# A change to a kernel

A Trainium2 kernel in raw Bass. Each change is traced through the code before it is run; then its result is given, and at the end why.

## The inputs

From the reference program:

~~~python
D_MODEL = 1024
BATCH = 1
SEQ = 256
DEPTH = 2
DEC_BATCH = 8
DEC_SEQ = 8
PAST_LEN = 1024
PAGE_SIZE = 128
F32 = jnp.float32
RMS_EPS = 1e-6
CONV_WIDTH = 4
SSD_HEADS = 8
SSD_HEAD_DIM = 64
SSD_INNER = SSD_HEADS * SSD_HEAD_DIM
SSD_GROUPS = 2
SSD_STATE = 64
SSD_CONV_DIM = SSD_INNER + 2 * SSD_GROUPS * SSD_STATE
SSD_CHUNK = 64
HG_HEADS = 4
HG_KEY = 128
HG_VAL = 128
HG_INNER = HG_HEADS * HG_VAL
HG_CHUNK = 16
MLA_HEADS = 8
MLA_Q_LORA = 256
MLA_KV_LORA = 256
MLA_NOPE = 64
MLA_ROPE = 32
MLA_V = 64
MLA_INNER = MLA_HEADS * MLA_V
ROPE_THETA = 10000.0
Q_BLOCK = 128
LRU_WIDTH = 512
LRU_BLOCKS = 8
LRU_BLOCK_DIM = LRU_WIDTH // LRU_BLOCKS
LRU_C = 8.0
N_BRANCH = 4
BRANCH_WIDTH = 512
IN_SIZES = (SSD_INNER, SSD_CONV_DIM, SSD_HEADS,
            HG_HEADS * HG_KEY, HG_HEADS * HG_KEY, HG_INNER, HG_INNER,
            MLA_Q_LORA, MLA_KV_LORA, MLA_ROPE,
            LRU_WIDTH, LRU_WIDTH,
            N_BRANCH * D_MODEL)
D_IN = sum(IN_SIZES)
MOE_GROUPS = 4
~~~

The reference program's inputs, by name, type and shape:

~~~text
x_prompt: float32 [1, 256, 1024]
x_sample: float32 [8, 8, 1024]
c_prompt: float32 [1, 1024]
c_sample: float32 [8, 1024]
cache_kv_latent: float32 [2, 80, 128, 256]
cache_k_rope: float32 [2, 80, 128, 32]
state_ssm: float32 [2, 8, 8, 64, 64]
state_ssm_conv: float32 [2, 8, 3, 768]
state_hgrn: float32 [2, 8, 4, 128, 128]
state_lru: float32 [2, 8, 512]
state_lru_conv: float32 [2, 8, 3, 512]
page_table: int32 [8, 8]
norm1_g: float32 [2, 1024]
norm2_g: float32 [2, 1024]
w_mod: float32 [2, 1024, 6144]
b_mod: float32 [2, 6144]
w_in: float32 [2, 1024, 9000]
ssd_conv_w: float32 [2, 4, 768]
ssd_conv_b: float32 [2, 768]
ssd_dt_bias: float32 [2, 8]
ssd_a_log: float32 [2, 8]
ssd_d: float32 [2, 8]
ssd_norm_g: float32 [2, 512]
hg_lb_raw: float32 [2, 512]
hg_norm_g: float32 [2, 128]
mla_q_norm_g: float32 [2, 256]
mla_w_uq: float32 [2, 256, 768]
mla_kv_norm_g: float32 [2, 256]
mla_w_ukv: float32 [2, 256, 1024]
lru_conv_w: float32 [2, 4, 512]
lru_conv_b: float32 [2, 512]
lru_w_r: float32 [2, 8, 64, 64]
lru_b_r: float32 [2, 512]
lru_w_i: float32 [2, 8, 64, 64]
lru_b_i: float32 [2, 512]
lru_a: float32 [2, 512]
w_branch: float32 [2, 4, 512, 1024]
w_out: float32 [2, 1024, 1024]
moe_w_grp: float32 [2, 1024, 4]
moe_b_grp: float32 [2, 4]
moe_w_rt: float32 [2, 1024, 32]
moe_b_rt: float32 [2, 32]
moe_w_gate: float32 [2, 32, 1024, 256]
moe_w_up: float32 [2, 32, 1024, 256]
moe_w_down: float32 [2, 32, 256, 1024]
final_norm_g: float32 [1024]
~~~

## The kernel

This version passes the check below. Parts that the changes do not touch are left out, as marked.

~~~python
from contextlib import ExitStack
import concourse.bass as bass
import numpy as np
from concourse import mybir
ALU = mybir.AluOpType
ACT = mybir.ActivationFunctionType
AX = mybir.AxisListType
F32 = mybir.dt.float32
I32 = mybir.dt.int32
U32 = mybir.dt.uint32
P = 128
DEPTH, D, SEQ, NB, TS = 2, 1024, 256, 8, 8
NSAMP = NB * TS
T = SEQ + NSAMP
KD = D // P
NREQ = 1 + NB
PAST, PAGE = 1024, 128
NPAGE = PAST // PAGE
KEY_ROW = 256 + 32
EPS = 1e-6
NH, HD, NST = 8, 64, 64
HG_LEVELS = (2, 4, 8, 16, 32, 64, 128, 256)
MH, NOPE, ROPE = 8, 64, 32
ATT_SCALE = float((NOPE + ROPE) ** -0.5)
# ... lines 25 to 30 stand in the diff
XBC0, LX0, HF0, Z0, HQ0, HI0, HG0, QD0, KVD0, LY0, GL0 = 0, 6, 10, 14, 18, 22, 26, 30, 32, 34, 38
NPROJ = 70
NDENSE = 40
SUM = 6
C_N1, C_N2, C_BMOD, C_CW, C_CB, C_SSDN, C_HG0, C_HG1, C_SEL, C_HGN, C_QN, C_KVN, C_BR, C_BI, C_LA, C_DSK, C_DTB, C_ALOG = (
    0, 8, 16, 64, 104, 114, 118, 122, 126, 127, 128, 130, 132, 136, 140, 144, 148, 149)
NCOLS = 150
class Chain:
    def __init__(self, sem):
        self.sem, self.n = sem, 0
    def link(self, eng, ins):
        self.n += 1
        ins.then_inc(self.sem, 1)
        eng.wait_ge(self.sem, self.n)
# ... lines 45 to 55 left out
    return K.nc.scalar.activation(out, total, ACT.Sqrt, bias=K.eps[:, 0:1], scale=1.0 / n)
def prompt(ap):
    return ap[:, :, 0:SEQ]
def sample(ap):
    return ap[:, :, SEQ:T].rearrange("p k (b t) -> p k b t", t=TS)
def mod_product(K, pe, bank, silu_c, panel, first, last):
    for q in range(4):
        mm = pe.matmul(K.ps[32 * q:32 * q + NREQ, bank, :], silu_c, panel[:, q * 512:(q + 1) * 512], start=first, stop=last)
# ... lines 64 to 66 left out
def mod_rows(K, dst, bank, part):
    for q in range(4):
        ins = K.nc.vector.tensor_copy(dst[32 * q:32 * q + NREQ, part, :], K.ps[32 * q:32 * q + NREQ, bank, :])
    return ins
def mod_rows_on_scalar(K, dst, bank):
    for q in range(4):
        ins = K.nc.scalar.copy(dst[32 * q:32 * q + NREQ, 0, :], K.ps[32 * q:32 * q + NREQ, bank, :])
# ... lines 74 to 76 left out
        mm = pe.transpose(K.ps[:, bank, m * P:(m + 1) * P], rows[:, part, m * P:(m + 1) * P], K.ident[:, :])
    return mm
def mod_add_bias(K, bank, i):
    return K.nc.vector.tensor_tensor(
        K.mod[:, 16 * i:16 * i + 16, :].rearrange("p (q m) r -> p q m r", q=4),
        K.ps[:, bank, :].rearrange("p (m q r) -> p q m r", m=4, q=4)[:, :, :, 0:NREQ],
        K.cols[:, C_BMOD + 16 * i:C_BMOD + 16 * i + 16].rearrange("p (q m) -> p q m", q=4).unsqueeze(3
                                                                 ).to_broadcast([P, 4, 4, NREQ]), ALU.add)
def norm_gain(K, n, c):
# ... lines 86 to 96 stand in the diff
    def __init__(self, K, l, win):
        self.K, self.l, self.win, self.done, self.copied, self.loaded = K, l, win, 0, 0, IN_SLOTS
    def load_tile(self, sp, i):
        n = self.FIRST + i
        sp.dma_start(self.win[:, n % IN_SLOTS], self.K.d["w_in"][self.l, n:n + 1].rearrange("o p k n -> p (o k) n")
# ... lines 102 to 108 stand in the diff
            sp.wait_ge(self.K.lsem("fl_done"), self.loaded - IN_SLOTS + 1)
            self.load_tile(sp, self.loaded)
            self.loaded += 1
    def products(self, pe, count):
        K = self.K
        for _ in range(min(count, self.TILES * KD - self.done)):
            i, k = self.done // KD, self.done % KD
            j = (self.FIRST + i) % IN_SLOTS
            if k == 0:
                pe.wait_ge(K.lsem(f"fl_loaded{j}"), 16 * (i // IN_SLOTS + 1))
                if i >= 2:
                    pe.wait_ge(K.lsem(f"fl_copied{i % 2}"), i // 2)
            mm = pe.matmul(K.ps[:, self.BANKS[i % 2], 0:T], self.win[:, j, k, :], K.h[:, k, :], start=(k == 0), stop=(k == KD - 1))
            if k == KD - 1:
                mm.then_inc(K.lsem("fl_done"), 1)
            self.done += 1
# ... lines 125 to 127 left out
    def copy(self, act, count=1):
        K = self.K
        for _ in range(count):
            i = self.copied
            act.wait_ge(K.lsem("fl_done"), i + 1)
            K.nc.scalar.copy(K.proj[:, self.FIRST + i, :], K.ps[:, self.BANKS[i % 2], 0:T]).then_inc(K.lsem(f"fl_copied{i % 2}"), 1)
            self.copied += 1
# ... lines 135 to 137 left out
def keep_warm(K, pe, bank, count):
    for _ in range(count):
        pe.matmul(K.ps[:, bank, 0:T], K.ones[:, :], K.causal[:, 0:T], start=True, stop=True)
def sum_over_partitions(K, pe, out, tiles, start=True):
    for n, tile in enumerate(tiles):
        mm = pe.matmul(out, K.ones[:, :], tile, start=(n == 0), stop=(n == len(tiles) - 1))
    return mm
def normalise_on_scalar(K, act, n, tag, scaled=False):
    s = K.sem
    for k in range(KD):
        if not scaled:
            act.wait_ge(s(tag + "_scaled"), k // 2 + 1)
        K.nc.scalar.activation(K.h[:, k, 0:SEQ], K.h[:, k, 0:SEQ], ACT.Identity, scale=K.gain[:, n, k, 0:1],
                               bias=K.mod[:, 24 * n + k, 0:1]).then_inc(s(tag + "_prompt"), 1)
def normalise_on_vector(K, dve, link, n, tag, rstd=None):
    v, s = K.nc.vector, K.sem
    def scale(i):
        v.tensor_tensor(K.h[:, 2 * i:2 * i + 2, :], K.x[:, 2 * i:2 * i + 2, :],
                        rstd.unsqueeze(1).to_broadcast([P, 2, T]), ALU.mult).then_inc(s(tag + "_scaled"), 1)
# ... lines 157 to 172 left out
def router_norm_stage(K, R, wb):
    nc, s = K.nc, K.sem
    with K.tile("n2_rstd_row", [P, T], F32) as rstd, nc.Block(no_gpsimd_drain=True) as block:
        @block.scalar
        def _(act):
            act.wait_ge(s("n2_added"), 1)
            root_of_mean(K, rstd[:, :], K.ps[:, 0, 0:T], D).then_inc(s("n2_root"), 1)
            normalise_on_scalar(K, act, 1, "n2")
        @block.vector
        def _(dve):
            v, link = nc.vector, lambda ins: K.vc.link(dve, ins)
            dve.wait_ge(s("n2_root"), 1)
            link(v.reciprocal(rstd[:, :], rstd[:, :]))
            normalise_on_vector(K, dve, link, 1, "n2", rstd[:, :])
# ... lines 187 to 206 left out
def final_norm_stage(K):
    nc, s = K.nc, K.sem
    rstd = end_rstd(K)
    with nc.Block(no_gpsimd_drain=True) as block:
        @block.vector
        def _(dve):
            v = nc.vector
            for k in range(KD):
                ins = v.scalar_tensor_tensor(out=K.h[:, k, :], in0=K.x[:, k, :], scalar=K.fin[:, k:k + 1], in1=rstd,
                                             op0=ALU.mult, op1=ALU.mult)
                if k % 4 == 3:
                    ins.then_inc(s("nf_ready"), 1)
        @block.sync
        def _(sp):
            for i in range(2):
# ... lines 222 to 235 stand in the diff
        @block.sync
        def _(sp):
# ... lines 238 to 257 stand in the diff
                             ).then_inc(K.lsem("h_stored"), 16)
        @block.tensor
        def _(pe):
            def late_mod(k):
                for n in range(2):
                    pe.wait_ge(s(f"late_loaded{n}"), k * 16 + 16)
# ... lines 264 to 376 stand in the diff
    act.wait_ge(s("dt_copied"), 1)
    link(a.activation(dtt[:, 0, :], K.dt[:, :], ACT.Identity, bias=K.cols[0:NH, C_DTB:C_DTB + 1]))
    link(a.activation(dtt[:, 1, :], dtt[:, 0, :], ACT.Abs))
# ... lines 380 to 386 stand in the diff
    link(v.tensor_scalar(dtt[:, 2, :], K.dt[:, :], K.acol[:, 0:1], -1.0, ALU.mult, ALU.mult))
    link(v.tensor_tensor_scan(K.acs[0:NH, :], K.keep[0:NH, :], dtt[:, 2, :], 0.0, ALU.mult, ALU.add))
    v.tensor_tensor(dtt[:, 0, 0:SEQ], K.acs[0:NH, SEQ - 1:SEQ].to_broadcast([NH, SEQ]), K.acs[0:NH, 0:SEQ], ALU.subtract)
# ... lines 390 to 436 stand in the diff
            flat[:, 2048:4096].rearrange("p (q b n) -> p q b n", q=4, b=NB))
def ssd_stage(K, l, F):
    nc, s = K.nc, K.sem
    REG = ((0, P, 0, SEQ, 0), (P, P, P, P, SEQ), (SEQ, NSAMP, SEQ, NSAMP, SEQ + P))
    SC = SEQ + P + NSAMP
    ACS_BANKS = (4, 5, 0)
    with ExitStack() as e:
        sb = lambda n, sh: e.enter_context(K.tile("t_" + n, sh, F32))
        xT, bT, rT = sb("ssd_xT", [P, 3, 512]), sb("ssd_bT", [P, 3, P]), sb("ssd_rT", [P, 3, 3, NH])
# ... lines 446 to 448 left out
        E, M = sb("ssd_E", [P, 2, SC]), sb("ssd_M", [P, 4, SC])
        h0T, h0 = ssd_states(K)
        hout = sb("ssd_hout", [P, 4, NREQ, NST])
# ... lines 452 to 457 left out
        block = e.enter_context(nc.Block(no_gpsimd_drain=True))
        XB, BB, CB = K.proj[:, XBC0:XBC0 + 4], K.proj[:, XBC0 + 4], K.proj[:, XBC0 + 5]
        @block.sync
        def _(sp):
            F.load(sp, 6)
            sp.wait_ge(s("ssd_state_used"), 2)
            sp.dma_start(K.d["o_ssm"][l], hout[:, :, :, :]).then_inc(s("ssm_stored"), 16)
            F.load(sp, 2)
            sp.wait_ge(s("ssm_stored"), 16)
        @block.tensor
        def _(pe):
            for r, (s0, n, _, _, _) in enumerate(REG):
# ... lines 470 to 472 left out
                for q, row in enumerate((K.acs[0:NH, :], K.dt, K.wend)):
                    c0 = 3 * P + (r * 3 + q) * NH
# ... lines 475 to 490 left out
            for n in range(2):
                for j in range(4):
                    for g in range(2):
                        half = slice(64 * g, 64 * g + 64)
# ... lines 495 to 528 left out
            for g in range(2):
# ... lines 530 to 532 left out
                for q in range(2):
                    for j in range(2):
                        own, c0 = slice(32 * j, 32 * j + 32), (2 * g + q) * P
# ... lines 536 to 543 left out
        def _(dve):
# ... lines 545 to 558 left out
            dve.sem_inc(s("ssd_tm_read"), 1)
# ... lines 560 to 575 left out
            dve.sem_inc(s("ssd_cbm"), 1)
# ... lines 577 to 632 left out
        def _(act):
            a = nc.scalar
            a.copy(K.acs[32:32 + NH, :], K.acs[0:NH, :]).then_inc(s("acs_twice"), 1)
            a.activation(zs, K.proj[:, Z0:Z0 + 4, :], ACT.Silu).then_inc(s("ssd_zs"), 1)
            act.wait_ge(s("ssd_acspair"), 1)
            a.activation(ep[:, :, :].rearrange("p q t -> p (q t)"), K.ps[:, 3, 0:4 * NSAMP], ACT.Exp).then_inc(s("ssd_ep"), 1)
            act.wait_ge(s("ssd_carried"), 1)
            for g in range(2):
                a.copy(carried[:, g].rearrange("p n c -> p (n c)"), K.ps[:, g, :]).then_inc(s("ssd_carried_copied"), 1)
            F.copy(act)
            for h in range(NH):
                act.wait_ge(s("ssd_seg"), h + 1)
                a.activation(E[:, h % 2, :], E[:, h % 2, :], ACT.Exp).then_inc(s("ssd_E"), 1)
# ... lines 646 to 655 left out
    for r, (s0, n, t0, m, c0) in enumerate(REG):
# ... lines 657 to 660 left out
def hgrn_scores_stage(K, l, G, F):
    nc, s = K.nc, K.sem
    TILES = ((0, P), (P, P), (SEQ, NSAMP))
    with (K.tile("u_hg_D", [P, 3, 4, T], F32) as Dk, K.tile("hg_mask", [P, len(HG_LEVELS) - 1, T], I32) as mask,
# ... lines 665 to 668 left out
        def _(sp):
            sp.dma_start(mask[:, :, :], K.d["k_mask"]).then_inc(s("hg_mask_loaded"), 16)
            F.load(sp, 5)
        def halves(ap, L):
            if L <= TS:
                w = ap.rearrange("p h (n c) -> p (h n) c", c=L)
            else:
                w = ap[:, :, 0:SEQ].rearrange("p h (n c) -> p h n c", c=L)
            if L <= TS:
                return w[:, :, 0:L // 2], w[:, :, L // 2:L], w[:, :, L // 2 - 1:L // 2].to_broadcast([P, 4 * T // L, L // 2])
            return (w[:, :, :, 0:L // 2], w[:, :, :, L // 2:L],
                    w[:, :, :, L // 2 - 1:L // 2].to_broadcast([P, 4, SEQ // L, L // 2]))
# ... lines 681 to 691 left out
        def _(dve):
            v, link = nc.vector, lambda ins: K.vc.link(dve, ins)
            link(v.memset(G.A[:, :, SEQ:T], 0.0))
            def decays(n):
                L = HG_LEVELS[n]
# ... lines 697 to 699 left out
                v.tensor_tensor(d2, b2, ref, ALU.subtract).then_inc(s("hg_seg"), 1)
            def weights(n):
                L = HG_LEVELS[n]
# ... lines 703 to 729 left out
            dve.sem_inc(s("hg_bank_free"), 1)
# ... lines 731 to 738 left out
        def _(act):
            for n, L in enumerate(HG_LEVELS):
                act.wait_ge(s("hg_seg"), n + 1)
                w = Dk[:, n % 3, :, 0:width(L)]
                nc.scalar.activation(w, w, ACT.Exp).then_inc(s("hg_D"), 1)
                if n >= 1:
                    F.copy(act, 2 if n == 1 else n % 2)
        @block.tensor
        def _(pe):
# ... lines 748 to 752 left out
            for n, L in enumerate(HG_LEVELS):
# ... lines 754 to 757 left out
                W = Dk[:, n % 3]
# ... lines 759 to 766 left out
def hgrn_output_stage(K, l, G, F):
    nc, s = K.nc, K.sem
    REG = ((0, P), (P, P), (SEQ, NSAMP))
    with ExitStack() as e:
# ... lines 771 to 777 left out
        block = e.enter_context(nc.Block(no_gpsimd_drain=True))
# ... lines 779 to 795 left out
        def _(dve):
# ... lines 797 to 812 left out
            v.tensor_tensor(kw[:, :, :], kw[:, :, :], G.k[:, :, :], ALU.mult).then_inc(s("hg_kw"), 1)
# ... lines 814 to 818 left out
            for h in range(4):
                if h >= 2:
                    dve.wait_ge(s("hg_state"), h - 1)
                v.tensor_tensor(vm[:, h % 2], vT[0:NSAMP, 2, h].unsqueeze(1).to_broadcast([NSAMP, NB // 2, P]),
                                K.ownb[:, :].unsqueeze(2).to_broadcast([NSAMP, NB // 2, P]), ALU.mult).then_inc(s("hg_vm"), 1)
# ... lines 824 to 838 left out
        def _(act):
# ... lines 840 to 843 left out
            a.activation(be[:, :, :], be[:, :, :], ACT.Exp).then_inc(s("hg_kw_exp"), 1)
            a.activation(K.proj[:, HG0:HG0 + 4, :], K.proj[:, HG0:HG0 + 4, :], ACT.Silu).then_inc(s("hg_silu"), 1)
# ... lines 846 to 862 left out
        def _(pe):
# ... lines 864 to 880 left out
            for h in range(4):
# ... lines 882 to 887 left out
                for b in range(NB):
                    r0, c0 = 32 * (b % 4), P * (b // 4)
# ... lines 890 to 918 left out
def lru_gates_on_scalar(K, act, link, U):
# ... lines 920 to 922 left out
    a.activation(U.soft[:, 1], U.soft[:, 0], ACT.Ln, bias=1.0).then_inc(s("lru_ln"), 1)
    for n in range(8):
        dst, c0, c = (U.r, C_BR, n) if n < 4 else (U.i, C_BI, n - 4)
# ... lines 926 to 928 left out
def lru_decay_on_scalar(K, act, U):
# ... lines 930 to 933 left out
    a.activation(U.r, U.r, ACT.Exp).then_inc(s("lru_a"), 1)
# ... lines 935 to 939 left out
def lru_log_decay(K, dve, link, U):
# ... lines 941 to 946 left out
    v.tensor_tensor(U.r, U.r, U.soft[:, 3].unsqueeze(2).to_broadcast([P, 4, T]), ALU.mult).then_inc(s("lru_loga"), 1)
# ... lines 948 to 982 left out
def mla_project_stage(K, l, A, F):
    nc, s = K.nc, K.sem
    with ExitStack() as e:
# ... lines 986 to 989 left out
        U = Core()
# ... lines 991 to 994 left out
        block = e.enter_context(nc.Block(no_gpsimd_drain=True))
# ... lines 996 to 1171 left out
def mla_prompt_stage(K, l, A, F):
    nc, s = K.nc, K.sem
    flat = K.proj[:, :, :].rearrange("p n t -> p (n t)")
    p_last = flat[:, 0:4 * SEQ].rearrange("p (h k) -> p h k", h=4)
    pT = flat[:, 4 * SEQ:4 * SEQ + 2 * MH * P].rearrange("p (j h q) -> p j h q", j=2, h=MH)
    with (K.tile("pr_stat", [P, 4, 4, 4], F32) as st, K.tile("pr_p", [P, 4, SEQ], F32) as p_first,
# ... lines 1178 to 1202 left out
        def _(sp):
            for g in range(2):
                load_keys(K, sp, l, g, A.pages[0], A.keys)
                load_values(K, sp, l, g, A.pages[0], A.values)
            F.load(sp, 4)
            A.pages[3] = page_numbers(K, sp, 3, slice(0, NPAGE // 2))
        @block.tensor
        def _(pe):
# ... lines 1211 to 1215 left out
            def turn(u):
                n, g, j = TURNS[u]
                pe.wait_ge(s("pr_p"), 2 * n + g + 1)
                if u >= 2:
                    pe.wait_ge(s("pr_pT_copied"), u - 1)
                for h in range(4):
                    mm = pe.transpose(K.ps[:, TURN_BANK[u], h * P:(h + 1) * P], p(n, g)[:, h, j * P:(j + 1) * P], K.ident[:, :])
                mm.then_inc(s("pr_pT"), 1)
# ... lines 1224 to 1281 left out
        def _(act):
            def exp(n, g):
                q = 2 * n + g
                act.wait_ge(s("pr_arg"), q + 1)
                for h in range(4):
                    ins = nc.scalar.activation(p(n, g)[:, h, :], scores(n, g)[:, h, :], ACT.Exp, scale=ATT_SCALE,
                                               bias=st[:, q, 1, h:h + 1], accum_out=st[:, q, 2, h:h + 1])
# ... lines 1289 to 1315 left out
def page_numbers(K, eng, n, columns=slice(0, NPAGE)):
    return [(r, j, eng.value_load(K.table[0:1, (2 * n + r) * NPAGE + j:(2 * n + r) * NPAGE + j + 1],
                                  min_val=0, max_val=K.n_pool - 1))
            for j in range(*columns.indices(NPAGE)) for r in range(2)]
# ... lines 1320 to 1327 left out
def mla_sample_stage(K, l, A, F):
    nc, s = K.nc, K.sem
    NK, PAIRS, HALF = PAST + NSAMP, NB // 2, NPAGE // 2
    PER_HALF = 16 * 2 * HALF
    SCORES, OWN, OUT, TURNED = (1, 0), 2, 3, (4, 5)
    with ExitStack() as e:
# ... lines 1334 to 1342 left out
        block = e.enter_context(nc.Block(no_gpsimd_drain=True))
# ... lines 1344 to 1362 left out
        def _(pe):
# ... lines 1364 to 1382 left out
            def turn(n, g):
                pe.wait_ge(s(f"sa_exp{g}"), n + 1)
                if g == 0:
                    pe.transpose(K.ps[0:NSAMP, OWN, P:2 * P], p[:, PAST:NK], K.ident[:, :])
                for j in range(HALF):
                    mm = pe.transpose(K.ps[:, TURNED[g], j * P:(j + 1) * P], p_half[g][:, j * P:(j + 1) * P], K.ident[:, :])
                mm.then_inc(s("sa_pT"), 1)
# ... lines 1390 to 1492 left out
        def _(sp):
            for n in range(1, MERGE_SLOTS):
                load_merge_panel(K, sp, l, n, wb)
# ... lines 1496 to 1510 left out
        def _(act):
            open_gates(K, 0)
        @block.vector
        def _(dve):
            dve.wait_ge(s("yc_done"), 1)
            nc.vector.tensor_copy(K.proj[:, HF0:HF0 + 4, SEQ:T], K.ps[:, 7, 0:4 * NSAMP].rearrange("p (q t) -> p q t", q=4))
# ... lines 1517 to 1596 left out
        def _(act):
            for n in range(1, 4):
                open_gates(K, n).then_inc(s("mg_gates"), 1)
            act.wait_ge(s("mg_read"), 32)
            nc.scalar.activation(squares[:, 5, 0:1], K.eps[:, 0:1], ACT.Sqrt)
            for m in range(KD):
                act.wait_ge(s("mg_x"), m + 1)
                if m >= 6:
                    act.wait_ge(s("n2_presum"), m - 5)
                nc.scalar.activation(squares[:, m if m < 6 else m - 5, :], K.x[:, m, :], ACT.Square).then_inc(s("n2_sq"), 1)
# ... lines 1607 to 1640 left out
def router_stage(K, l, R):
    nc, s = K.nc, K.sem
    with ExitStack() as e:
        sb = lambda n, sh: e.enter_context(K.tile("t_" + n, sh, F32))
        bias = R.b_router
# ... lines 1646 to 1649 left out
        block = e.enter_context(nc.Block(no_gpsimd_drain=True))
        REG = ((0, P), (P, P), (SEQ, NSAMP))
        @block.sync
        def _(sp):
            if not K.last:
                sp.wait_ge(s("mod_done"), 1)
                for j in range(2, SLOTS):
                    load_down(K, sp, l, slice(j, j + 1), j, R.w_down)
            sp.wait_ge(s("h_tm"), 3)
            load_expert(K, sp, l, slice(SLOTS - 1, SLOTS), SLOTS - 1)
# ... lines 1660 to 1697 left out
        def _(dve):
# ... lines 1699 to 1712 left out
            G, E = L[:, :, 0:4], L[:, :, 4:36].rearrange("p r (g e) -> p r g e", g=4)
# ... lines 1714 to 1779 left out
def experts_stage(K, l, R, turn):
    nc, s = K.nc, K.sem
    PAIRS, QUADS, AHEAD = NEXP // 2, NEXP // 4, SLOTS // 2
    X, LIST, GU, HT, DN = 0, 2, 4, 5, 6
    with ExitStack() as e_:
# ... lines 1785 to 1791 left out
        block = e_.enter_context(nc.Block(no_gpsimd_drain=True))
# ... lines 1793 to 1885 left out
        def _(pe):
            def turn_x(p, half):
# ... lines 1888 to 1890 left out
                for k in range(4):
                    c0 = (4 * half + k) * P
# ... lines 1893 to 1905 left out
            def pick_x(half):
                for k in range(4):
                    c0 = (4 * half + k) * P
# ... lines 1909 to 2141 left out
        def _(sp):
            sp.dma_start(K.silu_c[:, :, :], d["c"]).then_inc(once["c_loaded"], 16)
            sp.dma_start(K.x[:, :, :], d["x"]).then_inc(once["x_loaded"], 16)
            for k in range(KD):
                sp.dma_start(panels[:, k], d["w_mod"][0, 0, k]).then_inc(once[f"panel_loaded{k}"], 16)
            load_first_tiles(K, sp, 0, win)
            for name, dst in (("fin", K.fin), ("table", K.table), *((f"k_{n}", consts[n]) for n in consts if n not in first)):
                sp.dma_start(whole(dst), d[name]).then_inc(K.consts_loaded, 16)
            K.const_count = 16 * (2 + len(consts) - len(first))
        @block.gpsimd
        def _(pool):
            nc.gpsimd.memset(K.krope[:, :], 0.0).then_inc(once["krope_cleared"], 1)
            pool.wait_ge(once["krope_cleared"], 1)
# ... lines 2155 to 2207 left out
def build(nc, d, n_pool):
    K = Core()
    K.nc, K.d, K.n_pool = nc, d, n_pool
    with ExitStack() as ctx:
        def sb(name, shape, dt=F32):
            return ctx.enter_context(nc.sbuf_tensor("s_" + name, shape, dt))
# ... lines 2214 to 2218 left out
        def sem(name):
            if name not in phase_sems:
                phase_sems[name] = spare.pop() if spare else phase[0].enter_context(nc.semaphore(name))
            return phase_sems[name]
# ... lines 2223 to 2230 left out
                def _(sp):
                    for run in runs((*phase_sems.values(), *(layer_sems.values() if layer_too else ()))):
                        sp.sem_clear(run)
# ... lines 2234 to 2239 left out
        K.sem, K.lsem, K.retire = sem, layer_sems.get, retire
        K.tile = lambda name, shape, dt=F32, **where: nc.sbuf_tensor(f"{name}_{K.layer}", shape, dt, **where)
        K.ps = ctx.enter_context(nc.psum_tensor("ps", [P, 8, 512], F32))
        K.x, K.wide = sb("x", [P, KD, T]), sb("proj_and_h", [P, NPROJ + KD, T])
        K.proj, K.h = K.wide[:, 0:NPROJ, :], K.wide[:, NPROJ:NPROJ + KD, :]
        K.krope = sb("krope", [P, T])
        K.cols, K.mod, K.gain = sb("cols", [P, NCOLS]), sb("mod", [P, 48, NREQ]), sb("gain", [P, 2, 8, NREQ])
        K.silu_c, K.fin, K.table = sb("silu_c", [P, KD, NREQ]), sb("fin", [P, KD]), sb("table", [1, NB * NPAGE], I32)
# ... lines 2248 to 2252 left out
        K.ident, K.ones, K.causal, K.keep = (consts[n] for n in ("ident", "ones", "causal", "keep"))
        K.ownb, K.own = (consts[n] for n in ("ownb", "own"))
        K.cos, K.sin, K.sin_turned, K.turn, K.eye = (consts[n] for n in ("cos", "sin", "sin_turned", "turn", "eye"))
        K.row_select, K.eps, K.later, K.iota, K.slot, K.first_slot, K.token = (consts[n] for n in ("row_select", "eps", "later", "iota", "slot", "first_slot", "token"))
        K.consts_loaded = ctx.enter_context(nc.semaphore("consts_loaded"))
# ... lines 2258 to 2268 left out
                def _(sp):
                    for run in runs(once.values()):
                        sp.sem_clear(run)
        for l in range(DEPTH):
# ... lines 2273 to 2315 left out
            with ExitStack() as e:
                R = Core()
# ... lines 2318 to 2361 left out
    half = ROPE // 2
# ... lines 2363 to 2366 left out
    turn = np.zeros((ROPE, ROPE), f)
# ... lines 2368 to 2395 left out
def lay_out(w):
# ... lines 2397 to 2421 left out
    W = A["w_in"]
# ... lines 2423 to 2427 left out
    S = A["state_ssm"]
# ... lines 2429 to 2432 left out
    C, R = A["cache_kv_latent"], A["cache_k_rope"]
# ... lines 2434 to 2438 left out
    uq, half = A["mla_w_uq"].reshape(Lr, 2, P, MH, NOPE + ROPE), ROPE // 2
# ... lines 2440 to 2442 left out
    U = A["mla_w_ukv"].reshape(Lr, 256, MH, 128)
# ... lines 2444 to 2487 left out
~~~

## The check

Each version is built for the chip and then run in the instruction-level simulator with its race detector on. The run must end, and the outputs must be finite and agree with the reference within bounds. A version can fail by a data race, a semaphore race, a deadlock, NaN or inf, wrong values, a read of memory that it has not written, or a refusal by the build. The simulator fills memory that was never written with NaN and refuses most reads of bytes that still belong to an earlier tile.

## Change 1, to the kernel above

~~~diff
--- before.py
+++ after.py
@@ -25,6 +25,7 @@
 NEXP, HID = 32, 256
 CAP, SLOTS = 64, 6
 IN_SLOTS = 4
+PAIR_SLOTS, PAIRS_IN = 4, 20
 MAX_PASS = -(-T // CAP)
 BIG = 1e30
 BEYOND = 65536.0
@@ -86,11 +87,20 @@
     return K.nc.vector.scalar_tensor_tensor(out=K.gain[:, n], in0=K.mod[:, 24 * n + 8:24 * n + 16, :], scalar=1.0,
                                             in1=K.cols[:, c:c + 8].unsqueeze(2).to_broadcast([P, 8, NREQ]),
                                             op0=ALU.add, op1=ALU.mult)
-def load_in_panel(K, sp, l, n, j, win):
-    sp.dma_start(win[:, j], K.d["w_in"][l, n].rearrange("o p k n -> p (o k) n")).then_inc(K.sem(f"in_loaded{j}"), 16)
+def pair_slot(K, win, i):
+    j = i % PAIR_SLOTS
+    if j < 2:
+        return win[:, 2 * j:2 * j + 2]
+    flat = K.proj[:, :, :].rearrange("p n t -> p (n t)")[:, 55 * T + (j - 2) * 2 * D:55 * T + (j - 1) * 2 * D]
+    return flat.rearrange("p (o k c) -> p o k c", o=2, k=KD)
+def load_pair(K, sp, l, i, win):
+    for o in range(2):
+        n = 2 * i + o
+        sp.dma_start(pair_slot(K, win, i)[:, o], K.d["w_in"][l, n:n + 1].rearrange("o p k n -> p (o k) n")
+                     ).then_inc(K.sem(f"in_loaded{i % PAIR_SLOTS}"), 16)
 def load_first_tiles(K, sp, l, win):
-    for j in range(IN_SLOTS):
-        load_in_panel(K, sp, l, slice(j, j + 1), j, win)
+    for i in range(2):
+        load_pair(K, sp, l, i, win)
 class Filler:
     FIRST, TILES = NDENSE, NPROJ - NDENSE
     BANKS = (7, 6)
@@ -102,7 +112,8 @@
                        ).then_inc(self.K.lsem(f"fl_loaded{n % IN_SLOTS}"), 16)
     def load_first(self, sp):
         for i in range(IN_SLOTS):
-            sp.wait_ge(self.K.sem("in_tile_done"), self.FIRST - IN_SLOTS + i + 1)
+            sp.wait_ge(self.K.sem("in_m2"), PAIRS_IN - PAIR_SLOTS + i // 2)
+            sp.wait_ge(self.K.sem("in_s4"), PAIRS_IN - PAIR_SLOTS + i // 2)
             self.load_tile(sp, i)
     def load(self, sp, count):
         for _ in range(min(count, self.TILES - self.loaded)):
@@ -222,14 +233,24 @@
                 sp.wait_ge(s("nf_ready"), i + 1)
                 sp.dma_start(K.d["o_y"][:, 4 * i:4 * i + 4], K.h[:, 4 * i:4 * i + 4, :]).then_inc(s("y_stored"), 16)
             sp.wait_ge(s("y_stored"), 32)
+def turned_sums(K):
+    flat = K.proj[:, :, :].rearrange("p n t -> p (n t)")
+    t = flat[:, 40 * T:48 * T].rearrange("p (q k t) -> p q k t", q=4, k=KD // 2)
+    sums = flat[:, 48 * T:48 * T + 4 * KD // 2 * P].rearrange("p (b q k c) -> p b q k c", b=2, q=2, k=KD // 2)
+    return t, sums
 def projection_stage(K, l, G, win, wmod, F):
     nc, s = K.nc, K.sem
-    BANKS, NCONV = 5, 10
     MOD, SMALL = 5, 7
+    LOW, HIGH, HALF = slice(0, KD // 2), slice(KD // 2, KD), T // 2
     rows, wsm = spare_panel(wmod), wmod[:, 2, 0:KD * (ROPE + NH)].rearrange("p (k c) -> p k c", k=KD)
     dtt = wmod[0:NH, 2, 1024:1024 + 3 * T].rearrange("p (q t) -> p q t", q=3)
+    ht, sums = turned_sums(K)
+    left, right = slice(0, HALF), slice(HALF, T)
+    chain_bank, low_bank, high_bank = (0, 3), (1, 4), (2, SMALL)
+    chain = lambda i, q: K.ps[:, chain_bank[i % 2], q * HALF:(q + 1) * HALF]
     with (K.tile("conv_in", [P, 10, NB, 3], F32) as cin, K.tile("conv_out", [P, 10, NREQ, 3], F32) as cout,
           K.tile("work", [P, 12 * T], F32) as work, K.tile("hg_lb", [P, 4, 4], F32) as lb,
+          K.tile("in_s4", [P, 2, KD // 2, P], F32) as last_sum, K.tile("in_u3", [P, HALF], F32) as u3,
           nc.Block(no_gpsimd_drain=True) as block):
         xx = work[:, 0:10 * CONV_X].rearrange("p (c x) -> p c x", c=10)
         t = work[:, :].rearrange("p (n h t) -> p n h t", n=3, h=4)
@@ -238,20 +259,28 @@
             if l:
                 load_first_tiles(K, sp, l, win)
             load_late_mod(K, sp, l, slice(0, 1), wmod)
+            for i in (2, 3):
+                load_pair(K, sp, l, i, win)
             for r in range(2):
                 sp.dma_start(K.selhead[32 * r:32 * r + NH, :, :], K.d["k_selhead"]).then_inc(s("sel_loaded"), 16)
             sp.dma_start(K.selpair[:, :, :], K.d["k_selpair"]).then_inc(s("sel_loaded"), 16)
-            for n in range(IN_SLOTS, NDENSE):
-                sp.wait_ge(s("in_tile_done"), n - IN_SLOTS + 1)
-                load_in_panel(K, sp, l, slice(n, n + 1), n % IN_SLOTS, win)
-                k = (n - 3) // IN_SLOTS
-                if n == IN_SLOTS * k + 3 and 1 <= k < KD:
+            for i in range(PAIR_SLOTS, PAIRS_IN):
+                if i == PAIR_SLOTS:
+                    sp.wait_ge(s("in_tile_done"), 2)
+                else:
+                    sp.wait_ge(s("in_m2"), i - PAIR_SLOTS)
+                    sp.wait_ge(s("in_s4"), i - PAIR_SLOTS)
+                load_pair(K, sp, l, i, win)
+                k = i // 2 - 1
+                if i % 2 == 0 and k < KD:
                     sp.wait_ge(s("late_used"), k)
                     load_late_mod(K, sp, l, slice(k, k + 1), wmod)
+            F.load_first(sp)
             h0T, h0 = ssd_states(K)
+            sp.wait_ge(s("in_m2"), PAIRS_IN - 1)
+            sp.wait_ge(s("in_s4"), PAIRS_IN - 1)
             sp.dma_start(h0T, K.d["ssm_T"][l]).then_inc(s("h0T_loaded"), 16)
             sp.dma_start(h0, K.d["ssm_P"][l]).then_inc(s("h0_loaded"), 16)
-            F.load_first(sp)
             if l == 0:
                 zeros = K.krope[P // 2:P, :].unsqueeze(1).to_broadcast([P // 2, 2 * D // 64, T])
                 sp.dma_start(K.d["rows"].rearrange("(p n) c -> p (n c)", p=P // 2).rearrange("p (a t) -> p a t", t=T), zeros
@@ -264,113 +293,231 @@
                 for n in range(2):
                     mm = mod_product(K, pe, MOD + n, K.silu_c[:, k, :], wmod[:, n], k == 0, k == KD - 1)
                 mm.then_inc(s("late_used"), 1)
+            def product(out, weights, values):
+                for k in range(KD // 2):
+                    mm = pe.matmul(out, weights[:, k, :], values[:, k, :], start=(k == 0), stop=(k == KD // 2 - 1))
+                return mm
+            def seven_products(i):
+                pair, old = pair_slot(K, win, i), i - 2
+                low, high = low_bank[i % 2], high_bank[i % 2]
+                pe.wait_ge(s(f"in_loaded{i % PAIR_SLOTS}"), (i // PAIR_SLOTS) * 32 + 32)
+                if i == 2:
+                    pe.wait_ge(s("in_copied"), 1)
+                if old > 0:
+                    pe.wait_ge(s("in_u3"), old)
+                product(chain(i, 0), pair[:, 0, LOW], K.h[:, LOW, left]).then_inc(s("in_m1"), 1)
+                if i == 1:
+                    pe.wait_ge(s("in_turned"), 4)
+                pe.wait_ge(s("in_s2"), i)
+                product(chain(i, 1), sums[:, i % 2, 1], ht[:, 1])
+                pe.wait_ge(s("in_s3"), i)
+                product(chain(i, 2), pair[:, 1, LOW], ht[:, 2]).then_inc(s("in_m7"), 1)
+                if i == 2:
+                    pe.wait_ge(s("dt_copied"), 1)
+                if old > 0:
+                    pe.wait_ge(s("in_c12"), old)
+                product(K.ps[:, high, right], sums[:, i % 2, 0], ht[:, 0]).then_inc(s("in_m5"), 1)
+                product(K.ps[:, high, left], pair[:, 1, HIGH], ht[:, 3]).then_inc(s("in_m4"), 1)
+                if i == 1:
+                    pe.wait_ge(s("in_copied"), 2)
+                if old > 0:
+                    pe.wait_ge(s("in_c11"), old)
+                product(K.ps[:, low, left], pair[:, 0, HIGH], K.h[:, HIGH, left]).then_inc(s("in_m2"), 1)
+                pe.wait_ge(s("in_s4"), i)
+                product(K.ps[:, low, right], last_sum[:, i % 2], K.h[:, HIGH, right]).then_inc(s("in_m3"), 1)
             if l:
-                keep_warm(K, pe, BANKS - 1, 3)
+                keep_warm(K, pe, high_bank[1], 3)
             else:
-                pe.matmul(K.ps[:, BANKS - 1, 0:T], K.ones[:, :], K.x[:, 0, :], start=True, stop=True)
-            for n in range(NDENSE):
-                j, freed = n % IN_SLOTS, n - BANKS + 1
-                pe.wait_ge(s(f"in_loaded{j}"), (n // IN_SLOTS) * 16 + 16)
-                if 1 <= freed <= NCONV:
-                    pe.wait_ge(s("in_copied"), freed)
-                if freed > NCONV:
-                    pe.wait_ge(s("in_evacuated"), freed - NCONV)
+                pe.matmul(K.ps[:, high_bank[1], 0:T], K.ones[:, :], K.x[:, 0, :], start=True, stop=True)
+            pe.wait_ge(s("in_loaded0"), 32)
+            for n in range(2):
                 for k in range(KD):
                     if n == 0:
                         pe.wait_ge(s("n1_prompt"), k + 1)
                         pe.wait_ge(s("n1_samples"), k // 2 + 1)
-                    mm = pe.matmul(K.ps[:, n % BANKS, 0:T], win[:, j, k, :], K.h[:, k, :], start=(k == 0), stop=(k == KD - 1))
+                    mm = pe.matmul(K.ps[:, 4 * n, 0:T], win[:, n, k, :], K.h[:, k, :], start=(k == 0), stop=(k == KD - 1))
                 mm.then_inc(s("in_tile_done"), 1)
-                if n == NCONV - 1:
-                    pe.wait_ge(s("small_loaded"), 16)
-                    for k in range(KD):
-                        mm = pe.matmul(K.ps[0:ROPE + NH, SMALL, 0:T], wsm[:, k, :], K.h[:, k, :],
-                                       start=(k == 0), stop=(k == KD - 1))
-                    mm.then_inc(s("small_done"), 1)
-                if n % 4 == 3 and n < 4 * KD:
-                    late_mod(n // 4)
-                if n == NDENSE - 2:
+            pe.wait_ge(s("small_loaded"), 16)
+            for k in range(KD):
+                mm = pe.matmul(K.ps[0:ROPE + NH, SMALL, 0:T], wsm[:, k, :], K.h[:, k, :],
+                               start=(k == 0), stop=(k == KD - 1))
+            mm.then_inc(s("small_done"), 1)
+            for i in range(1, PAIRS_IN):
+                seven_products(i)
+                if i % 2 == 1 and i < 2 * KD:
+                    late_mod(i // 2)
+                if i == PAIRS_IN - 2:
                     pe.wait_ge(s("late_rows_copied"), 1)
                     mod_turn(K, pe, rows, 0, MOD)
                     mod_turn(K, pe, rows, 1, MOD + 1).then_inc(s("late_turned"), 1)
+        @block.gpsimd
+        def _(pool):
+            for i in range(1, PAIRS_IN):
+                pair = pair_slot(K, win, i)
+                a11, a21, a22 = pair[:, 0, LOW], pair[:, 1, LOW], pair[:, 1, HIGH]
+                pool.wait_ge(s(f"in_loaded{i % PAIR_SLOTS}"), (i // PAIR_SLOTS) * 32 + 32)
+                if i > 2:
+                    pool.wait_ge(s("in_m5"), i - 2)
+                nc.gpsimd.tensor_tensor(sums[:, i % 2, 0], a21, a22, ALU.add).then_inc(s("in_s1"), 1)
+                nc.gpsimd.tensor_tensor(a21, a11, a21, ALU.subtract).then_inc(s("in_s3"), 1)
         @block.vector
         def _(dve):
             v, link = nc.vector, lambda ins: K.vc.link(dve, ins)
+            done, work_done = [0], [0]
+            def second_sum(i):
+                dve.wait_ge(s(f"in_loaded{i % PAIR_SLOTS}"), (i // PAIR_SLOTS) * 32 + 32)
+                dve.wait_ge(s("in_s1"), i)
+                if i > 2:
+                    dve.wait_ge(s("in_m5"), i - 2)
+                    dve.wait_ge(s("in_s4"), i - 2)
+                v.tensor_tensor(sums[:, i % 2, 1], sums[:, i % 2, 0], pair_slot(K, win, i)[:, 0, LOW], ALU.subtract
+                                ).then_inc(s("in_s2"), 1)
+            def last_weight_sum(i):
+                dve.wait_ge(s("in_s2"), i)
+                if i > 2:
+                    dve.wait_ge(s("in_m3"), i - 2)
+                v.tensor_tensor(last_sum[:, i % 2], pair_slot(K, win, i)[:, 0, HIGH], sums[:, i % 2, 1], ALU.subtract
+                                ).then_inc(s("in_s4"), 1)
+            def add_products(i):
+                n, low, high = 2 * i, low_bank[i % 2], high_bank[i % 2]
+                halves = lambda ap: ap.rearrange("p (q t) -> p q t", q=2)
+                dve.wait_ge(s("in_m1_copied"), i)
+                dve.wait_ge(s("in_m7"), i)
+                v.tensor_tensor(K.proj[:, n, right], chain(i, 1), K.proj[:, n, left], ALU.add).then_inc(s("in_u2"), 1)
+                dve.wait_ge(s("in_u2"), i)
+                v.tensor_tensor(u3[:, :], chain(i, 2), K.proj[:, n, right], ALU.add).then_inc(s("in_u3"), 1)
+                dve.wait_ge(s("in_m3"), i)
+                v.tensor_tensor(K.proj[:, n, :], K.ps[:, low, 0:T], K.proj[:, n, :], ALU.add).then_inc(s("in_c11"), 1)
+                dve.wait_ge(s("in_u3"), i)
+                dve.wait_ge(s("in_m4"), i)
+                v.tensor_tensor(halves(K.proj[:, n + 1, :]), halves(K.ps[:, high, 0:T]),
+                                u3[:, :].unsqueeze(1).to_broadcast([P, 2, HALF]), ALU.add).then_inc(s("in_c22"), 1)
+                dve.wait_ge(s("in_c11"), i)
+                v.tensor_tensor(K.proj[:, n, right], K.ps[:, high, right], K.proj[:, n, right], ALU.add
+                                ).then_inc(s("in_c12"), 1)
+            def next_pair():
+                i = done[0] = done[0] + 1
+                if i > 1:
+                    add_products(i - 1)
+                if i + 2 < PAIRS_IN:
+                    second_sum(i + 2)
+                if i + 1 < PAIRS_IN:
+                    last_weight_sum(i + 1)
+            def pairs_until(i):
+                while done[0] < i:
+                    next_pair()
+            def step(elements):
+                work_done[0] += elements
+                if work_done[0] >= STEP and done[0] < PAIRS_IN:
+                    work_done[0] = 0
+                    next_pair()
+            def pair_ready(i):
+                pairs_until(i + 1)
+                if i:
+                    for name in ("in_c12", "in_c22"):
+                        dve.wait_ge(s(name), i)
             normalise_on_vector(K, dve, link, 0, "n1", end_rstd(K) if l else None)
-            for n in range(NCONV):
+            second_sum(1)
+            dve.wait_ge(s("n1_prompt"), KD)
+            dve.wait_ge(s("n1_samples"), KD // 2)
+            link(v.tensor_tensor(ht[:, 0], K.h[:, LOW, right], K.h[:, LOW, left], ALU.subtract))
+            dve.sem_inc(s("in_turned"), 1)
+            v.tensor_tensor(ht[:, 1], K.h[:, HIGH, right], ht[:, 0], ALU.subtract).then_inc(s("in_turned"), 1)
+            v.tensor_tensor(ht[:, 2], K.h[:, HIGH, right], K.h[:, LOW, right], ALU.subtract).then_inc(s("in_turned"), 1)
+            dve.wait_ge(s("in_turned"), 3)
+            v.tensor_tensor(ht[:, 3], K.h[:, HIGH, left], ht[:, 1], ALU.subtract).then_inc(s("in_turned"), 1)
+            for n in range(2):
                 dve.wait_ge(s("in_tile_done"), n + 1)
-                v.tensor_copy(K.proj[:, n, :], K.ps[:, n % BANKS, 0:T]).then_inc(s("in_copied"), 1)
+                v.tensor_copy(K.proj[:, n, :], K.ps[:, 4 * n, 0:T]).then_inc(s("in_copied"), 1)
+            last_weight_sum(1)
             dve.wait_ge(K.consts_loaded, K.const_count)
             dve.wait_ge(s("small_done"), 1)
             v.tensor_copy(K.krope[0:ROPE, :], K.ps[0:ROPE, SMALL, 0:T])
             v.tensor_copy(K.dt[:, :], K.ps[ROPE:ROPE + NH, SMALL, 0:T]).then_inc(s("dt_copied"), 1)
+            second_sum(2)
             link(v.memset(rows[:, :, :], 0.0))
-            dve.wait_ge(s("in_copied"), NCONV)
-            conv_on_vector(K, dve, link, xx, cin, cout)
-            dt_on_vector(K, dve, link, dtt)
-            dve.wait_ge(s("in_evacuated"), HF0 + 4 - NCONV)
-            hgrn_gates_on_vector(K, dve, link, G, t, lb)
+            dve.wait_ge(s("in_copied"), 2)
+            conv_on_vector(K, dve, link, xx, cin, cout, pair_ready, step)
+            dt_on_vector(K, dve, link, dtt, step)
+            pair_ready(HF0 // 2 + 1)
+            hgrn_gates_on_vector(K, dve, link, G, t, lb, step, pairs_until)
+            pairs_until(2 * KD + 1)
             dve.wait_ge(s("late_used"), KD)
             mod_rows(K, rows, MOD, 0)
             mod_rows(K, rows, MOD + 1, 1).then_inc(s("late_rows_copied"), 1)
+            pairs_until(PAIRS_IN - 1)
             dve.wait_ge(s("late_turned"), 1)
             mod_add_bias(K, MOD, 1)
             link(mod_add_bias(K, MOD + 1, 2))
             norm_gain(K, 1, C_N2)
+            pairs_until(PAIRS_IN)
         @block.scalar
         def _(act):
             a, link = nc.scalar, lambda ins: K.ac.link(act, ins)
+            taken = [0]
+            def copies_until(i):
+                while taken[0] < min(i, PAIRS_IN - 1):
+                    taken[0] += 1
+                    act.wait_ge(s("in_m1"), taken[0])
+                    a.copy(K.proj[:, 2 * taken[0], left], chain(taken[0], 0)).then_inc(s("in_m1_copied"), 1)
+            def turn(count=1):
+                copies_until(taken[0] + count)
             normalise_on_scalar(K, act, 0, "n1", scaled=(l == 0))
             act.dma_start(wsm[:, :, :], K.d["w_small"][l]).then_inc(s("small_loaded"), 16)
             act.dma_start(cin[:, :, :, :], K.d["conv_state"][l]).then_inc(s("conv_in_loaded"), 16)
-            def evacuate(n0, n1):
-                for n in range(n0, n1):
-                    act.wait_ge(s("in_tile_done"), n + 1)
-                    a.copy(K.proj[:, n, :], K.ps[:, n % BANKS, 0:T]).then_inc(s("in_evacuated"), 1)
-                    if 24 <= n < 24 + NPAGE:
-                        for pair in (1, 2):
-                            K.value_pages[pair] += page_numbers(K, act, pair, slice(n - 24, n - 23))
             K.value_pages = {1: [], 2: []}
             act.wait_ge(K.consts_loaded, K.const_count)
             dt_on_scalar(K, act, link, dtt)
-            evacuate(NCONV, 18)
+            turn()
+            for pair in (1, 2):
+                for n in range(NPAGE):
+                    K.value_pages[pair] += page_numbers(K, act, pair, slice(n, n + 1))
+                    if n % 2:
+                        turn()
+            copies_until(CONV_END)
             act.wait_ge(s("conv_done"), 1)
-            XBC = K.proj[:, XBC0:XBC0 + 6, :]
-            a.activation(XBC, XBC, ACT.Silu)
+            for c in range(0, 6, 2):
+                XBC = K.proj[:, XBC0 + c:XBC0 + c + 2, :]
+                a.activation(XBC, XBC, ACT.Silu)
+                turn()
             act.dma_start(K.d["o_conv"][l], cout[:, :, :, :]).then_inc(s("conv_stored"), 16)
             act.wait_ge(s("wend_arg"), 1)
             a.activation(dtt[:, 1, :], dtt[:, 0, :], ACT.Exp).then_inc(s("wend_exp"), 1)
-            evacuate(18, 24)
-            hgrn_gates_on_scalar(K, act, link, G, t, lb)
-            evacuate(24, NDENSE)
+            hgrn_gates_on_scalar(K, act, link, G, t, lb, turn, copies_until)
+            copies_until(PAIRS_IN)
             act.wait_ge(s("conv_stored"), 16)
 TAPS = 4
 SEG = TS + TAPS - 1
 CONV_S0 = TAPS - 1 + SEQ
 CONV_X = CONV_S0 + NB * SEG
-def conv_on_vector(K, dve, link, xx, cin, cout):
+STEP, CONV_END, NUMER_END = 3400, 11, 15
+def conv_on_vector(K, dve, link, xx, cin, cout, pair_ready, step):
     v, s, W = K.nc.vector, K.sem, TAPS - 1
     seg = xx[:, :, CONV_S0:CONV_X].rearrange("p c (b t) -> p c b t", t=SEG)
     v.memset(xx[:, :, 0:W], 0.0)
-    v.tensor_copy(xx[:, :, W:CONV_S0], prompt(K.proj)[:, XBC0:XBC0 + 10, :])
-    for b in range(NB):
-        v.tensor_copy(xx[:, :, CONV_S0 + b * SEG + W:CONV_S0 + (b + 1) * SEG],
-                      K.proj[:, XBC0:XBC0 + 10, SEQ + b * TS:SEQ + (b + 1) * TS])
     dve.wait_ge(s("conv_in_loaded"), 16)
-    link(v.tensor_copy(seg[:, :, :, 0:W], cin[:, :, :, :]))
-    v.tensor_copy(cout[:, :, 0, :], xx[:, :, SEQ:CONV_S0])
-    v.tensor_copy(cout[:, :, 1:NREQ, :], seg[:, :, :, TS:SEG])
-    for w in range(TAPS):
-        for c in range(10):
-            tile = XBC0 + c
-            tap = K.cols[:, C_CW + 4 * c + w:C_CW + 4 * c + w + 1]
-            for y, x in ((K.proj[:, tile, 0:SEQ], xx[:, c, w:w + SEQ]),
-                         (K.proj[:, tile, SEQ:T].rearrange("p (b t) -> p b t", t=TS), seg[:, c, :, w:w + TS])):
-                if w == 0:
-                    ins = v.tensor_scalar(y, x, tap, K.cols[:, C_CB + c:C_CB + c + 1], ALU.mult, ALU.add)
-                else:
-                    ins = v.scalar_tensor_tensor(out=y, in0=x, scalar=tap, in1=y, op0=ALU.mult, op1=ALU.add)
-        link(ins)
+    v.tensor_copy(seg[:, :, :, 0:W], cin[:, :, :, :])
+    for p in range(5):
+        pair_ready(p)
+        c0 = 2 * p
+        both = slice(c0, c0 + 2)
+        v.tensor_copy(xx[:, both, W:CONV_S0], prompt(K.proj)[:, XBC0 + c0:XBC0 + c0 + 2, :])
+        link(v.tensor_copy(seg[:, both, :, W:SEG], sample(K.proj[:, XBC0 + c0:XBC0 + c0 + 2, :])))
+        v.tensor_copy(cout[:, both, 0, :], xx[:, both, SEQ:CONV_S0])
+        v.tensor_copy(cout[:, both, 1:NREQ, :], seg[:, both, :, TS:SEG])
+        step(900)
+        for w in range(TAPS):
+            for c in (c0, c0 + 1):
+                tile = XBC0 + c
+                tap = K.cols[:, C_CW + 4 * c + w:C_CW + 4 * c + w + 1]
+                for y, x in ((K.proj[:, tile, 0:SEQ], xx[:, c, w:w + SEQ]),
+                             (K.proj[:, tile, SEQ:T].rearrange("p (b t) -> p b t", t=TS), seg[:, c, :, w:w + TS])):
+                    if w == 0:
+                        ins = v.tensor_scalar(y, x, tap, K.cols[:, C_CB + c:C_CB + c + 1], ALU.mult, ALU.add)
+                    else:
+                        ins = v.scalar_tensor_tensor(out=y, in0=x, scalar=tap, in1=y, op0=ALU.mult, op1=ALU.add)
+                link(ins)
+                step(620)
     dve.sem_inc(s("conv_done"), 1)
 def dt_on_scalar(K, act, link, dtt):
     a, s = K.nc.scalar, K.sem
@@ -380,7 +527,7 @@
     link(a.activation(K.acol[:, :], K.cols[0:NH, C_ALOG:C_ALOG + 1], ACT.Exp))
     link(a.activation(dtt[:, 1, :], dtt[:, 1, :], ACT.Exp, scale=-1.0))
     a.activation(dtt[:, 2, :], dtt[:, 1, :], ACT.Ln, bias=1.0).then_inc(s("dt_ready"), 1)
-def dt_on_vector(K, dve, link, dtt):
+def dt_on_vector(K, dve, link, dtt, step):
     v, s = K.nc.vector, K.sem
     dve.wait_ge(s("dt_ready"), 1)
     link(v.scalar_tensor_tensor(out=K.dt[:, :], in0=dtt[:, 0, :], scalar=0.0, in1=dtt[:, 2, :], op0=ALU.max, op1=ALU.add))
@@ -390,47 +537,69 @@
     ac = K.acs[0:NH, SEQ:T].rearrange("p (b t) -> p b t", t=TS)
     v.tensor_tensor(dtt[:, 0, SEQ:T].rearrange("p (b t) -> p b t", t=TS),
                     ac[:, :, TS - 1:TS].to_broadcast([NH, NB, TS]), ac, ALU.subtract).then_inc(s("wend_arg"), 1)
+    step(STEP)
     dve.wait_ge(s("wend_exp"), 1)
     v.tensor_tensor(K.wend[:, :], dtt[:, 1, :], K.dt[:, :], ALU.mult)
-def hgrn_gates_on_scalar(K, act, link, G, t, lb):
+def hgrn_gates_on_scalar(K, act, link, G, t, lb, turn, copies_until):
     a, s, x = K.nc.scalar, K.sem, K.proj[:, HF0:HF0 + 4, :]
     act.wait_ge(s("lb_diff"), 1)
     a.activation(lb[:, 3, :], lb[:, 3, :], ACT.Sigmoid).then_inc(s("lb_sig"), 1)
-    a.activation(G.k[:, :, :], x, ACT.Sigmoid, scale=-1.0).then_inc(s("hg_sig"), 1)
-    link(a.activation(t[:, 0], x, ACT.Abs))
-    a.activation(t[:, 0], t[:, 0], ACT.Exp, scale=-1.0).then_inc(s("hg_eabs"), 1)
+    halves = (slice(0, 2), slice(2, 4))
+    turn()
+    for half in halves:
+        a.activation(G.k[:, half, :], x[:, half, :], ACT.Sigmoid, scale=-1.0).then_inc(s("hg_sig"), 1)
+    turn()
+    for half in halves:
+        ins = a.activation(t[:, 0, half], x[:, half, :], ACT.Abs)
+    link(ins)
+    for half in halves:
+        a.activation(t[:, 0, half], t[:, 0, half], ACT.Exp, scale=-1.0).then_inc(s("hg_eabs"), 1)
     act.wait_ge(s("hg_arg"), 1)
-    a.activation(t[:, 1], t[:, 1], ACT.Exp)
-    a.activation(t[:, 2], t[:, 2], ACT.Exp).then_inc(s("hg_e"), 1)
+    for n in (1, 2):
+        for half in halves:
+            a.activation(t[:, n, half], t[:, n, half], ACT.Exp).then_inc(s("hg_e"), 1)
+        copies_until(NUMER_END)
     act.wait_ge(s("hg_numer"), 1)
-    a.activation(t[:, 1], t[:, 1], ACT.Ln).then_inc(s("hg_ln"), 1)
-    act.wait_ge(s("hg_eabs"), 1)
-    a.activation(t[:, 0], t[:, 0], ACT.Ln, bias=1.0).then_inc(s("hg_ln"), 1)
-def hgrn_gates_on_vector(K, dve, link, G, t, lb):
+    for half in halves:
+        a.activation(t[:, 1, half], t[:, 1, half], ACT.Ln).then_inc(s("hg_ln"), 1)
+    act.wait_ge(s("hg_eabs"), 2)
+    for half in halves:
+        a.activation(t[:, 0, half], t[:, 0, half], ACT.Ln, bias=1.0).then_inc(s("hg_ln"), 1)
+def hgrn_gates_on_vector(K, dve, link, G, t, lb, step, pairs_until):
     v, s, x = K.nc.vector, K.sem, K.proj[:, HF0:HF0 + 4, :]
     bc = lambda c: c.unsqueeze(2).to_broadcast([P, 4, T])
     v.tensor_tensor(lb[:, 3, :], K.cols[:, C_HG1:C_HG1 + 4], K.cols[:, C_HG0:C_HG0 + 4], ALU.subtract
                     ).then_inc(s("lb_diff"), 1)
     v.tensor_scalar(t[:, 1], x, 0.0, None, ALU.min)
     v.tensor_scalar(t[:, 2], x, 0.0, -1.0, ALU.max, ALU.mult).then_inc(s("hg_arg"), 1)
+    step(2100)
     dve.wait_ge(s("lb_sig"), 1)
     link(v.tensor_scalar(lb[:, 0, :], lb[:, 3, :], K.cols[:, C_SEL:C_SEL + 1], None, ALU.mult))
     v.tensor_scalar(lb[:, 1, :], lb[:, 0, :], -1.0, 1.0, ALU.mult, ALU.add)
     link(v.tensor_scalar(lb[:, 2, :], lb[:, 0, :], 0.0, None, ALU.is_equal))
-    dve.wait_ge(s("hg_sig"), 1)
+    dve.wait_ge(s("hg_sig"), 2)
     v.tensor_tensor(G.k[:, :, :], G.k[:, :, :], bc(lb[:, 1, :]), ALU.mult)
-    dve.wait_ge(s("hg_e"), 1)
+    step(1500)
+    dve.wait_ge(s("hg_e"), 4)
     link(v.tensor_tensor(t[:, 2], t[:, 2], bc(lb[:, 0, :]), ALU.mult))
+    step(1500)
     link(v.tensor_tensor(t[:, 1], t[:, 1], t[:, 2], ALU.add))
+    step(1500)
     v.tensor_scalar(t[:, 1], t[:, 1], LN_FLOOR, None, ALU.max).then_inc(s("hg_numer"), 1)
     dve.wait_ge(s("hg_numer"), 1)
     link(v.tensor_scalar(t[:, 2], x, -LOG_LN_FLOOR, 0.0, ALU.add, ALU.min))
+    step(800)
     link(v.tensor_tensor(t[:, 2], t[:, 2], bc(lb[:, 2, :]), ALU.mult))
-    dve.wait_ge(s("hg_ln"), 2)
+    step(1500)
+    pairs_until(NUMER_END)
+    dve.wait_ge(s("hg_ln"), 4)
     link(v.tensor_tensor(t[:, 1], t[:, 1], t[:, 0], ALU.subtract))
+    step(1500)
     link(v.tensor_tensor(t[:, 1], t[:, 1], t[:, 2], ALU.add))
+    step(1500)
     for h in range(4):
         v.tensor_tensor_scan(G.b[:, h, :], K.keep[:, :], t[:, 1, h, :], 0.0, ALU.mult, ALU.add)
+        step(800)
 def ssd_states(K):
     flat = K.proj[:, :, :].rearrange("p n t -> p (n t)")[:, (NPROJ - 16) * T:(NPROJ - 3) * T]
     return (flat[:, 0:2048].rearrange("p (b c) -> p b c", b=NB),
~~~

### Trace

**Step 1. Hunks in order.**
- Constants: `PAIR_SLOTS, PAIRS_IN = 4, 20`.
- `pair_slot`/`load_pair`: weights arrive as 20 pairs in four slots, two in `win` and two in `K.proj` from 55T. Each pair adds 32 to `in_loaded0..3`.
- `load_first`: waits on `in_m2` and `in_s4`.
- `turned_sums`: `ht` at 40T to 48T of `K.proj`, `sums` behind it. New tiles `in_s4` and `in_u3`.
- SP: pair loads, filler loads moved up, the state loads gated.
- PE: pair 0 by dense products in banks 0 and 4, pairs 1 to 19 by seven half-size products in banks 0 to 4 and 7.
- Pool: new sums. DVE: `next_pair`, `pairs_until`, `step`. ACT: `copies_until`, `turn`.
- `conv_on_vector`, `dt_on_vector` and both gate functions: `step`, `pair_ready` and `copies_until` woven in, with activations split into halves.

**Step 2. Is the seven-product algebra right?** Let A11, A12 be the halves of tile 0, A21, A22 those of tile 1, and B the quarters of `K.h`. S1 = A21+A22, S2 = S1−A11, S3 = A11−A21, S4 = A12−S2. `ht` holds T1 = B12−B11, T2 = B22−T1, B22−B12 and B21−T2. U2 = M1+M6 and u3 = U2+M7. C11 = M1+M2. C12 = U2+M3+M5. C22 = u3+M5. C21 = u3 plus A22·(B21−T2), whose sign is already turned. All four match the scheme.

**Step 3. Spaces inside `K.proj`.** T = 320. `ht` takes 4·4·160 = 2560 = 8T elements, 40T to 48T. `sums` takes 2048 elements, 15360 to 17408. The proj slots run from 17600 to 21696, below 70T = 22400. `ssd_states` starts at 54T = 17280, so it overlaps the end of `sums` and both slots. Do the state loads wait? They wait `in_m2` ≥ 19 and `in_s4` ≥ 19. On PE, M6, M7, M5 and M4 of pair 19 precede M2, and the Trainium skill's TensorE page says matmuls complete in program order. S4 is the last DVE reader. Those two waits close it. Where `end_rstd` lives stands in left-out lines.

**Step 4. Slot reuse.** Pair 4 refills slot 0 after `in_tile_done` ≥ 2, and pair 0 has only the dense readers. Pair 5 waits `in_m2` ≥ 1 and `in_s4` ≥ 1, so pair 1 is finished. Pair 19 waits for 15 in both. Filler tiles 0 and 1 replace pair 16 (wait 16), tiles 2 and 3 pair 17 (wait 17). `in_loaded` waits use full multiples of 32, and a later load is issued only after the earlier pair's users. No mixing of increments is found here.

**Step 5. Pool sums.** `sums[:, i % 2, 0]` waits `in_m5` ≥ i−2. S3 overwrites A21, which S1 reads, with no wait or drain between the two on Pool, and operands are SBUF only. PE waits `in_s3` before M7, and DVE waits `in_s1`. These waits hold; S3's overwrite of A21 rests on Pool's program order alone.

**Step 6. PSUM banks.** The chain needs 3·160 = 480 columns, within a bank. M1 increments `in_m1`, and ACT may copy `chain(i, 0)` while PE writes `chain(i, 1)` in the same bank: M6 waits `in_s2`, not `in_m1_copied`. The bytes are disjoint, but the Trainium skill's PSUM page names any two engines on one bank and quadrant a collision, so this is a real exposure. Whether they meet depends on timing.

**Step 7. Does DVE advance far enough for ACT?** The coupling is: M1 of pair i waits `in_u3` ≥ i−2, and `in_u3` number n comes from `add_products(n)`, called by `next_pair` number n+1.

Count `done` on DVE. Conv `pair_ready(0)` makes done = 1. Each conv pair gives `step(900)` and eight `step(620)`, with STEP = 3400 and a reset to 0 on firing.
- p = 0: 900+5·620 = 4000 fires, done 2, remainder 1860.
- p = 1: 2760, then 4000 fires, done 3; six more give 3720, done 4, remainder 0.
- p = 2: done 5, remainder 1860.
- p = 3: done 6, then 7, remainder 0.
- p = 4: done 8, remainder 1860.

The `pair_ready(p)` calls need only p+1 ≤ 5 and force nothing more after the first. In `dt_on_vector`, `step(STEP)` fires: done 9, hence `add_products(8)` and `in_u3` = 8. DVE next stands at `dve.wait_ge(s("wend_exp"), 1)`.

**Step 8. ACT before `wend_exp`.** After `dt_on_scalar`, `turn()` takes copy 1. The page loop calls `turn()` for odd n, four per pair, so taken = 9. Then comes `copies_until(CONV_END)` with CONV_END = 11: copies 10 and 11, each behind `act.wait_ge(s("in_m1"), taken[0])`. Only afterwards come the wait on `conv_done`, the three Silu calls and the Exp that increments `wend_exp`.

Copy 10 needs M1 of pair 10, which waits `in_u3` ≥ 8. That is met by `add_products(8)`, whose own copy 8 is already taken. Copy 11 needs M1 of pair 11, which waits `in_u3` ≥ 9, from `add_products(9)` in `next_pair` number 10.

**Step 9. Can anything else supply `in_u3` = 9?** Its only increment is in `add_products`, called from `next_pair`. The calls before the blocking wait are those in conv and `dt_on_vector`, all printed; the sums made earlier call `second_sum` and `last_weight_sum` directly. So DVE waits for `wend_exp` from ACT, ACT for `in_m1` = 11 from PE, and PE for `in_u3` = 9 from DVE. The cycle is closed, and holds on every schedule because the counts are fixed when the program is written out.

**Step 10. The remaining places.** A second cycle follows the same pattern. `copies_until(NUMER_END)` sits inside `for n in (1, 2)`, so ACT wants copy 15, hence `in_u3` ≥ 13, before the last two `hg_e` increments. At its wait `hg_e` ≥ 4 DVE has fired once more, with `step(2100)` and `step(1500)`, giving done = 10 and `in_u3` = 9. The tail is sound: by then done would be 16, `pairs_until(17)` precedes `late_rows_copied`, and the PE wait after pair 18 is met.

**Step 11. Weighing.** The three-engine cycle at pair 11 is certain in layer 0. The bank meeting in step 6 could be reported earlier, at pairs before 11, but rests on timing and on how strictly disjoint columns of one bank are judged. The forecast is a hang, with DVE at `wend_exp`, ACT at `in_m1` ≥ 11 and PE at `in_u3` ≥ 9.

Verdict before the run: it deadlocks (chance of passing: 6 in 100).

### Result

The version failed with a data race.

~~~text
PsumBankConflict: PSUM bank conflict (core 0): PE WRITE(ps) and the earlier DVE READ(ps) both use PSUM bank 7, partitions 0-31, and nothing orders them: the earlier instruction is DVE instruction #28 and engine PE is only synchronized with DVE instructions through #24.
Prior Instruction I-1245 : DVE TensorCopy wait:S[small_done]>=1 out=[dt.float32@s_krope_set:[[320, 32], [1, 320]]] in=[dt.float32@ps_set+3584:[[4096, 32], [1, 320]]] 
Current Instruction I-399 :  PE Matmult out=[dt.float32@ps_set+3744:[[4096, 128], [1, 160]]] in=[dt.float32@s_proj_and_h_set+12800:[[24960, 128], [1, 160]], dt.float32@s_proj_and_h_set+16384:[[24960, 128], [1, 128]]] start_tensor_calc=True stop_tensor_calc=False tile_size=(128, 128) tile_position=(0, 0) 
~~~

## Why change 1 failed

Another version passed the same check. Against the failing version (the hunks that bear on the fault; 9 others are left out):

~~~diff
--- before.py
+++ after.py
@@ -246,7 +246,7 @@
     dtt = wmod[0:NH, 2, 1024:1024 + 3 * T].rearrange("p (q t) -> p q t", q=3)
     ht, sums = turned_sums(K)
     left, right = slice(0, HALF), slice(HALF, T)
-    chain_bank, low_bank, high_bank = (0, 3), (1, 4), (2, SMALL)
+    chain_bank, low_bank, high_bank = (0, 3), (1, 4), (SMALL, 2)
     chain = lambda i, q: K.ps[:, chain_bank[i % 2], q * HALF:(q + 1) * HALF]
     with (K.tile("conv_in", [P, 10, NB, 3], F32) as cin, K.tile("conv_out", [P, 10, NREQ, 3], F32) as cout,
           K.tile("work", [P, 12 * T], F32) as work, K.tile("hg_lb", [P, 4, 4], F32) as lb,
~~~

The message's PE write is `product(K.ps[:, high, right], sums[:, i % 2, 0], ht[:, 0])` for pair 1. Offset 3744 is 7·512 + 160, so bank 7, right half. The operand at 12800 is 40·320, `ht[:, 0]`, and 16384 is 15360 + 1024, `sums[:, 1, 0]`. With `high_bank = (2, SMALL)` an odd pair uses `SMALL`, bank 7. That bank still holds the small product, which `v.tensor_copy(K.krope[0:ROPE, :], K.ps[0:ROPE, SMALL, 0:T])` reads.

The guard `pe.wait_ge(s("dt_copied"), 1)` stands under `if i == 2`, a pair that writes bank 2. At pair 1, before that write, PE waits only for the pair load, `in_turned`, `in_s2` and `in_s3`; none of these comes after the DVE copy, and the two that DVE increments stand before it in DVE's order. The message's "through #24" likely reflects `in_turned` at 4.

`high_bank = (SMALL, 2)` removes the fault: pair 1 takes bank 2, and pair 2, already guarded, is the first in bank 7. This is a cure.

A chip can be harmed, depending on timing. The columns overlap, so the product can overwrite `krope` or `dt` before they are copied, and the Trainium skill's PSUM page says engines meeting in one bank and quadrant raise `PSUM_COLLISION` with wrong data. The rule deciding the case is that page's and the message's.

The trace in hindsight. No step followed bank 7 from the small product to pair 1. Step 6 examined only the chain banks. `(2, SMALL)` indexed by `i % 2`, set beside `if i == 2:` and `dt_copied`, showed the guard on the wrong parity. The step 11 ranking also put the hang at pair 11 above an unordered access at pair 1. Step 11 let a bank report rest on timing and on disjoint columns, but the message asks only whether anything orders two accesses to one bank and partitions.

Step 6's exposure is real by the code: ACT copies after `in_m1` while PE writes the same bank. It was not the pair named.

The counts of steps 7 to 9 hold: nine `next_pair` calls, copy 11 needing `in_u3` ≥ 9. That hang was not run. The passing version ran to its end and so lacks it; the hunks that remove it are not printed here.

Step 8 omits the `turn()` after each Silu, copies 12 to 14. So step 10 errs: copy 15 is already demanded before `hg_sig`, and 16 before Abs, so `copies_until(NUMER_END)` adds nothing.

To carry over. When PSUM banks alternate by `i % 2` and one of them first served another result, find the first trip that writes that bank and check that the wait for its reader stands on that trip, ahead of the write, or earlier. An unordered access at an early trip is met before a deadlock at a later one.
